# A change to a kernel

A Trainium2 kernel in Tile. Each change is traced through the code before it is run; then its result is given, and at the end why.

## The inputs

From the reference program:

~~~python
D_MODEL = 1024
BATCH = 1
SEQ = 512
DEPTH = 1
N_META = 16
D_FF = 2816
RET_HEADS = 4
RET_DK = 256
RET_DV = 512
RET_CHUNK = 128
ATT_HEADS = 8
ATT_DH = 128
IDX_HEADS = 8
IDX_DH = 64
TOPK_MAX = 256
DSA_QBLOCK = 32
ROPE_THETA = 10000.0
EPS = 1e-6
RET_QK = RET_HEADS * RET_DK
RET_V = RET_HEADS * RET_DV
ATT_W = ATT_HEADS * ATT_DH
IDX_Q = IDX_HEADS * IDX_DH
IN_SPLITS = (RET_QK, RET_QK, RET_V, RET_V, ATT_W, ATT_W, ATT_W, IDX_Q, IDX_DH, IDX_HEADS, D_MODEL, D_MODEL)
D_IN = sum(IN_SPLITS)
kernel_name = 'hybrid_retention_dsa_macaron'
_drawn_inputs = setup_inputs
def setup_inputs(seed: int = 0) -> dict:
    key = jax.random.key(seed)
    ks = jax.random.split(key, 16)
    f32 = jnp.float32
    def dense(k, fan_in, fan_out):
        return jax.random.normal(k, (DEPTH, fan_in, fan_out), f32) * fan_in ** -0.5
    def gain(k, shape):
        return 1.0 + 0.02 * jax.random.normal(k, shape, f32)
    return {
        'x': jax.random.normal(ks[0], (BATCH, SEQ, D_MODEL), f32),
        'meta_tokens': jax.random.normal(ks[1], (N_META, D_MODEL), f32),
        'ffn1_norm': gain(ks[2], (DEPTH, D_MODEL)),
        'ffn1_w_gate': dense(ks[3], D_MODEL, D_FF),
        'ffn1_w_up': dense(ks[4], D_MODEL, D_FF),
        'ffn1_w_down': dense(ks[5], D_FF, D_MODEL),
        'mix_norm': gain(ks[6], (DEPTH, D_MODEL)),
        'w_in': dense(ks[7], D_MODEL, D_IN),
        'w_ret_out': dense(ks[8], RET_V, D_MODEL),
        'w_att_out': dense(ks[9], ATT_W, D_MODEL),
        'w_mix_out': dense(ks[10], D_MODEL, D_MODEL),
        'ffn2_norm': gain(ks[11], (DEPTH, D_MODEL)),
        'ffn2_w_gate': dense(ks[12], D_MODEL, D_FF),
        'ffn2_w_up': dense(ks[13], D_MODEL, D_FF),
        'ffn2_w_down': dense(ks[14], D_FF, D_MODEL),
        'final_norm': gain(ks[15], (D_MODEL,)),
    }
def setup_inputs(seed=0):
    import zlib
    import numpy as np
    out = dict(_drawn_inputs(seed))
    spreads = {}
    factors = {'ffn1_norm': 5.001, 'mix_norm': 3.563, 'ffn2_norm': 7.467, 'final_norm': 2.86}
    for name, (base, spread) in spreads.items():
        noise = np.random.default_rng([zlib.crc32(name.encode()), seed]).standard_normal(out[name].shape)
        drawn = base * np.exp(spread * noise) if base else spread * noise
        out[name] = __import__('jax').numpy.asarray(drawn.astype(out[name].dtype))
    for name, factor in factors.items():
        out[name] = (out[name] * factor).astype(out[name].dtype)
    return out
~~~

## The kernel

This version passes the check below. Parts that the changes do not touch are left out, as marked.

~~~python
import math
from contextlib import ExitStack
import numpy as np
import concourse.bass as bass
import concourse.tile as tile
from concourse import mybir
from concourse.masks import make_identity
from concourse._compat import with_exitstack
F32 = mybir.dt.float32
F32R = mybir.dt.float32r
AF = mybir.ActivationFunctionType
ALU = mybir.AluOpType
PSUM = bass.MemoryType.PSUM
DRAM = bass.MemoryType.DRAM
P = 128
D = 1024
KD = D // P
S = 512
NM = 16
T = S + NM
TX = 576
WPAD = 64
# ... lines 23 to 27 left out
DK = 256
# ... lines 29 to 37 left out
OFF_RQ, OFF_RK, OFF_RV, OFF_RG = 0, 1024, 2048, 4096
OFF_AQ, OFF_AK, OFF_AV = 6144, 7168, 8192
OFF_IQ, OFF_IK, OFF_GR, OFF_GA = 9216, 9728, 9800, 10824
# ... lines 41 to 43 left out
def _constants():
    pos = np.arange(T, dtype=np.float32)
    rope = np.zeros((3, 2, P, T), np.float32)
    for i, d in enumerate((64, 128, 256)):
# ... lines 48 to 51 left out
        cos = np.tile(np.cos(ang), (reps, 1))
        sin = np.tile(np.sin(ang), (reps, 1))
        if d < 256:
            sign = np.where((np.arange(P) % d) < d // 2, -1.0, 1.0)
            sin = sin * sign[:, None]
        rope[i, 0] = cos.astype(np.float32)
        rope[i, 1] = sin.astype(np.float32)
# ... lines 59 to 68 left out
def kernel_body(ctx: ExitStack, tc: tile.TileContext, x, meta, g1, wg1, wu1, wd1, gm,
# ... lines 70 to 73 left out
    wg1, wu1, wd1, w_in = wg1[0], wu1[0], wd1[0], w_in[0]
    w_ro, w_ao, w_mo = w_ro[0], w_ao[0], w_mo[0]
    wg2, wu2, wd2 = wg2[0], wu2[0], wd2[0]
    ctx.enter_context(tc.manual_schedule(engines={mybir.EngineType.PE}))
    def pool(name, bufs=1, space=None, side=None):
        kw = {} if space is None else {"space": space}
        if side is not None:
            kw["side"] = side
        return tc.tile_pool(name=name, bufs=bufs, reuse_waits="tile", **kw)
    cpool = ctx.enter_context(tc.tile_pool(name="cpool", bufs=1))
    xpool = ctx.enter_context(tc.tile_pool(name="xpool", bufs=1))
    wpool = ctx.enter_context(tc.tile_pool(name="wpool", bufs=2))
    dpool = ctx.enter_context(tc.tile_pool(name="dpool", bufs=1, space=DRAM))
# ... lines 87 to 95 left out
    def split(src, hi, lo, eng=nc.vector):
        nc.scalar.activation(hi, src, AF.Copy)
        eng.tensor_tensor(lo, src, hi.bitcast(F32), ALU.subtract)
    def split_gain(src, gain, hi, lo):
        ins = nc.scalar.activation(hi, src, AF.Identity, scale=gain)
# ... lines 101 to 103 left out
    def load_w(src, nk, n):
        raw = wpool.tile([P, 2048], F32, tag="raw", name="raw", bufs=2)
# ... lines 106 to 116 left out
    def mm3(outs, w, xs, nk, first=True, last=True, onto=False):
# ... lines 118 to 124 left out
    class Cols:
        def __init__(self, src, c0, n, nk=KD, step=2):
            self.src, self.c0, self.n, self.nk, self.step = src, c0, n, nk, step
            self.at, self.raw = 0, None
        def next_at(self, i):
            self.at = i
        def next(self):
            i = self.at
            self.at += 1
            j = i % self.step
            if j == 0:
                n = min(self.step, self.n - i) * P
                c = self.c0 + i * P
                self.raw = load_w(self.src[: self.nk * P, c : c + n], self.nk, n)
            return split_w(self.raw[:, :, j * P : (j + 1) * P])
    xs_now = {}
    def new_x(k, at=0):
# ... lines 142 to 147 left out
    REAL = slice(NM, T)
# ... lines 149 to 153 left out
    tp = {}
    def tmp():
        if tp.get("make"):
            return tp["make"]()
        return tp["pool"].tile([P, T], F32, tag="tmp", name="tmp", bufs=tp["bufs"])
# ... lines 159 to 165 left out
    def rstd_of(col, n, dim, dst, sp, psum, tail):
# ... lines 167 to 181 left out
        ps = psum()
        for c0 in range(0, n, S):
            cs = slice(c0, min(c0 + S, n))
# ... lines 185 to 188 left out
    def wide(n):
        return -(-n // 64) * 64
    def add_square(h, ssum, first, tpool, n=T, bufs=2, eng=nc.gpsimd):
# ... lines 192 to 201 left out
    vst = dpool.tile([6, P, 4, 4, P], F32, name="vst")
    vd = dpool.tile([6, 2, P, P], F32, name="vd")
    fq = dpool.tile([P, 4, S], F32, name="fq")
    fs = dpool.tile([P, 4, S], F32, name="fs")
    fk = dpool.tile([2, P, T], F32, name="fk")
    gd = dpool.tile([2 * KD, P, S], F32, name="gd")
    def gap(p, n):
        nc.gpsimd.memset(p.tile([P, n], F32, tag=f"gap{n}", name="gap"), 0.0)
# ... lines 210 to 216 left out
    def steps_through(steps):
# ... lines 218 to 221 left out
        def upper(i):
            if i < len(steps):
                v = steps[i][1]()
                n, c = v.shape[1:]
                at = (*steps[i], w_at[0])[3]
# ... lines 227 to 244 left out
    class Sevens:
# ... lines 246 to 251 left out
        def room(self, name):
            return self.rooms.tile([P, 4, self.th], F32, tag=name, name=name, bufs=2)
        def token_sums(self, p):
            self.tt = [p.tile([P, 2, 4, self.width], F32R, tag=f"t{c}", name=f"t{c}") for c in "hl"]
# ... lines 256 to 308 left out
        def seven(self, src_w, f, take, soon=False):
# ... lines 310 to 318 left out
            def pre2():
                raw = d["raw"]
# ... lines 321 to 323 left out
            def pre3():
                raw, s = d["raw"], d["s"]
# ... lines 326 to 359 left out
        def pair_steps(self, f, soon):
            d, th = {}, self.th
            def take_gate(i, ps, other):
                if i == 0:
                    d["g"], d["st"] = self.room("g"), self.room("st")
                g, st = d["g"], d["st"]
                if other is not None:
                    nc.vector.tensor_tensor(g[:, i], ps[:, :th], other, ALU.add)
                if i == 1:
                    self.behind.append(lambda: nc.scalar.activation(st[:, 0:2], g[:, 0:2], AF.Silu))
                elif i == 2:
                    self.behind.append(lambda: nc.scalar.activation(st[:, 2], ps[:, :th], AF.Silu))
                elif i == 3:
                    nc.scalar.activation(st[:, 3], g[:, 3], AF.Silu)
            def take_up(i, ps, other):
                if i == 0:
                    d["u"] = self.room("g")
                u, st = d["u"], d["st"]
                tiles = u.rearrange("p (a b) t -> p a (b t)", a=2)
                if other is not None:
                    nc.vector.tensor_tensor(u[:, i], ps[:, :th], other, ALU.add)
# ... lines 381 to 386 left out
                    nc.vector.tensor_tensor(u[:, 2], ps[:, :th], st[:, 2], ALU.mult)
                    self.hidden(f, tiles[:, 1], (1,))()
                else:
                    nc.scalar.activation(u[:, 2], ps[:, :th], AF.Copy)
# ... lines 391 to 402 stand in the diff
        st_pool = sts.enter_context(pool("st"))
        banks = sts.enter_context(pool("stps", 4, PSUM))
        mm_pools, mm_count = [gps, gps], [0]
        def pair_tile(name):
            i = mm_count[0]
            mm_count[0] += 1
# ... lines 409 to 415 stand in the diff
        def gains_in(i, n):
# ... lines 417 to 423 stand in the diff
        idle = st_pool.tile([P, 512], F32R, tag="idle", name="idle")
        nc.vector.memset(idle.bitcast(F32), 1.0)
        half = (slice(0, D // 2), slice(D // 2, D))
        xt = [st_pool.tile([n, D], F32, tag=f"xt{b}", name=f"xt{b}") for b, (_, n) in enumerate(bounds)]
        def load_x(b, cs):
            t0, n = bounds[b]
            if b == 0:
                nc.scalar.dma_start(xt[0][:NM, cs], meta[:, cs])
                nc.sync.dma_start(xt[0][NM:, cs], x[0 : P - NM, cs])
            else:
                nc.sync.dma_start(xt[b][:, cs], x[t0 - NM : t0 - NM + n, cs])
        def load_first(raw, i, ks):
            src = wg1[:, i * P : (i + 1) * P].rearrange("(k p) c -> p k c", p=P)
            nc.sync.dma_start(raw[:, ks], src[:, ks])
        first_raw = [wpool.tile([P, 2048], F32, tag="raw", name="raw", bufs=2)[:, : KD * P]
                     .rearrange("p (k c) -> p k c", k=KD) for _ in range(2)]
        lo, hi = slice(0, 4), slice(4, 8)
        for cs, ks in zip(half, (lo, hi)):
            for b in range(2):
                load_x(b, cs)
            load_first(first_raw[0], 0, ks)
        load_first(first_raw[1], 1, slice(0, KD))
        for b in range(2, 5):
            load_x(b, slice(0, D))
# ... lines 448 to 460 left out
        def taken(t, i):
            ps, hs, w, ks = t
            xh, xl = xs(ks[i])
            split_gain(ps[:, i * w : (i + 1) * w], gains[:, 0, ks[i] : ks[i] + 1], xh[:, hs], xl[:, hs])
        def kept(t, on_act):
            ps, hs, w, ks = t
            n = len(ks)
            k = slice(ks[0] % 4, ks[-1] % 4 + 1, 2) if n > 1 else slice(ks[0] % 4, ks[0] % 4 + 1)
            dst = hT4[ks[0] // 4][:, k, hs]
# ... lines 470 to 474 left out
        def new_w():
            return [wpool.tile([P, 1024 + WPAD], F32R, tag=n, name=n, bufs=3)[:, w_at[0] : w_at[0] + 1024]
                    .rearrange("p (k c) -> p k c", k=KD) for n in ("whi", "wlo")]
        def gate_part(i, h, ks, which=(0, 1, 2)):
            o, sl = halves(pss[i], CUT0)[0][h]
            w = first_ws[i]
            for k in ks:
                xh, xl = xs(k)
                for j in which:
                    a, m = ((w[0], xh), (w[0], xl), (w[1], xh))[j]
                    nc.tensor.matmul(o, a[:, k, :], m[:, sl], start=k == 0 and j == 0, stop=k == KD - 1 and j == 2)
        def square(b):
# ... lines 487 to 493 stand in the diff
        with tc.manual_schedule(engines={mybir.EngineType.PE, mybir.EngineType.Activation, mybir.EngineType.DVE}):
            pss = [pair_tile("psg"), pair_tile("psg")]
            keep_busy(10)
# ... lines 497 to 501 left out
            def weights(i, ks):
                split(first_raw[i][:, ks], first_ws[i][0][:, ks], first_ws[i][1][:, ks])
            first = [turned(0, (0, 2)), turned(0, (1, 3))]
            taken(first[0], 0)
            taken(first[1], 0)
# ... lines 507 to 510 left out
            first += [turned(0, (4, 6)), turned(0, (5, 7))]
            gate_part(0, 0, (0, 1), (2,))
            taken(first[0], 1)
            taken(first[1], 1)
# ... lines 515 to 518 left out
            taken(first[2], 0)
# ... lines 520 to 579 left out
        tp.update(pool=nrms.enter_context(pool("nrm", 1, side="right")), bufs=3)
        with tc.manual_schedule(engines=BUSY):
# ... lines 582 to 590 left out
            raw = load_w(wg1[:, 2 * P : 4 * P], KD, 2 * P)
# ... lines 592 to 608 left out
            raw = load_w(wu1[:, 2 * P : 4 * P], KD, 2 * P)
# ... lines 610 to 626 left out
        def down(f0, nf, taken_by):
            raws = {}
            steps = []
# ... lines 630 to 654 left out
        steps = down(0, 4, keep_sums)
# ... lines 656 to 661 left out
        n_busy = len(steps)
        steps += down(groups[-1], 6, leave_tokens)
        dv = {}
        first, second = slice(0, 2 * P), slice(2 * P, 4 * P)
# ... lines 666 to 675 left out
        def room(name):
            return dv["pool"].tile([P, 1024], F32, tag="rm", name=name, bufs=4)
        def place(tag):
            return dv["pool"].tile([P, 4, S], F32, tag=tag, name=tag)
        def out_tile():
            return dv["pool"].tile([P, T], F32, tag="ev", name="ev", bufs=2)
# ... lines 682 to 685 left out
        def normed_out(i):
            ps, r = early_ps[i], R2[:, early[i][1]]
            if i > 6:
                t = out_tile()
                nc.vector.tensor_tensor(t, ps, r, ALU.mult)
                nc.gpsimd.dma_start(fk[i - 7], t)
                return
            t = dv["q"][:, i, :NL] if i < 4 else dv["s"][:, i - 4, :]
            nc.vector.tensor_tensor(t, ps, r, ALU.mult)
            if i == 3:
                nc.gpsimd.dma_start(fq[:, :, :NL], dv["q"][:, :, :NL])
            if i > 3:
                nc.gpsimd.dma_start(fs[:, i - 4, :], t)
# ... lines 699 to 711 left out
        def split_xn(ks, sl):
            for k in ks:
                split(hT[k][:, sl], *(t[:, sl] for t in xs(k)))
        def early_step(i):
            c0, sl = early[i]
# ... lines 717 to 742 left out
        def beside_3():
            for i in range(3):
                normed_out(i)
            units[0].load("21")
        def beside_4():
            normed_out(3)
            with_norm(range(4))
        def beside_5():
            normed_out(4)
            with_norm(range(4, 8))
            for j in range(2):
                nc.gpsimd.tensor_copy(xlast[:, 4 * j : 4 * j + 4, :NM], hT4[j][:, :, S:])
            add_ts(1, bq[1, 2], bq[1, 1])
            units[0].load("22")
        def beside_6():
            normed_out(5)
# ... lines 759 to 761 left out
        def beside_7():
            normed_out(6)
            add_ts(4, bq[2, 1], ts[2])
            add_ts(3, bq[2, 2], bq[1, 2])
            split_ts(3)
        def beside_8():
            for k in range(KD):
                new_x(k, XO)
# ... lines 770 to 776 stand in the diff
        class Values:
            PRODUCTS = [("11", "B11", "X"), ("12", "B21", "Z"), ("s2", "T2", "X"), ("s1", "T1", "Y"),
                        ("21", "T3", "X"), ("12", "B22", "Y"), ("22", "T4", "X")]
            def __init__(self, u, c0):
                self.u, self.c0, self.q, self.d = u, c0, {}, {}
            def load(self, n):
                r0, c0 = (int(n[1]) - 1) * 4 * P, self.c0 + (int(n[0]) - 1) * S
                t = self.q[n] = place(f"w{n}")
                for j in (0, 2):
                    rows = slice(r0 + j * P, r0 + (j + 2) * P)
                    nc.sync.dma_start(t[:, j : j + 2], w_in[rows, c0 : c0 + S].rearrange("(k p) c -> p k c", p=P))
            def sums(self, n, j):
# ... lines 789 to 792 left out
                if n == 1:
                    nc.vector.tensor_tensor(s1_, a21, a22, ALU.add)
                    nc.vector.tensor_tensor(s2_, s1_, a11, ALU.subtract)
                elif n == 3:
                    nc.vector.tensor_tensor(a21, a11, a21, ALU.subtract)
                else:
                    nc.vector.tensor_tensor(a12, a12, s2_, ALU.subtract)
            def tokens(self, name, k, t):
                if name[0] == "T":
# ... lines 802 to 827 left out
            def steps(self, nxt, beside):
# ... lines 829 to 831 left out
                def step(i):
                    n, name, bank_ = self.PRODUCTS[i // 2]
                    j, onto = i % 2 * 2, i // 2 in (2, 4, 5, 6)
                    def pre():
                        if i in early_sums:
                            self.sums(*early_sums[i])
                    def run(w, lower):
                        if i in (0, 6):
                            t_ = mm_tile(f"psv{bank_}")
                            d[bank_] = [t_[:, :S], t_[:, S:]]
                            d[bank_ + "w"] = t_
                        if i == 2:
                            d["Z"] = [sm_tile("psvZ") for _ in range(2)]
                        for t in range(2):
                            for k in range(2):
                                xh, xl = self.tokens(name, j + k, t)
                                for m, (a, b) in enumerate(((xh, w[0]), (xl, w[0]), (xh, w[1]))):
                                    nc.tensor.matmul(d[bank_][t], a, b[:, k, :], start=not onto and j + k + m == 0,
                                                     stop=j + k == 3 and m == 2, skip_group_check=onto)
                            if t == 0:
                                lower()
                        if i == 2:
                            self.last_tokens()
                        if i in (1, 5, 7):
                            d[i] = room("part")
                            nc.scalar.activation(self.by_columns(d[i]), self.by_tokens(d[bank_ + "w"]), AF.Copy)
                        if i == 3:
                            for t in range(2):
                                r = self.by_columns(d[1])[:, t]
                                nc.vector.tensor_tensor(r, d["Z"][t].rearrange("p (c d) -> p c d", c=4), r, ALU.add)
                            self.leave(0, 0, d[1])
                        if i == 9:
                            self.take("X", d[7])
                            self.leave(1, 1, d[7])
                        if i == 11:
                            self.take("Y", d[5])
                            self.leave(0, 1, d[5])
                        if i == 13:
                            r = room("part")
                            nc.scalar.activation(self.by_columns(r), self.by_tokens(d["Xw"]), AF.Copy)
                            self.leave(1, 0, r)
                        if i in beside:
                            beside[i]()
                        if nxt and i in after:
                            nxt.load(after[i])
                    return (pre, lambda: q[n][:, j : j + 2], run, XO)
                return [step(i) for i in range(14)]
        def gate_step(c0, i):
            raw = {}
            def pre():
                raw[0] = load_w(w_in[:, c0 : c0 + P], KD, P)
            def run(w, lower):
# ... lines 884 to 890 stand in the diff
        first_rg = []
        def rg_step(i):
            def pre():
                if i == 0:
                    early_raw["rg"] = load_w(w_in[:, OFF_RG : OFF_RG + 2 * P], KD, 2 * P)
            def run(w, lower):
                ps = sm_tile("psrg")
                mm3([(ps, REAL)], w, xs, KD)
                lower()
                first_rg.append(ps)
            return (pre, lambda: early_raw["rg"][:, :, i * P : (i + 1) * P], run, 0)
# ... lines 902 to 909 stand in the diff
            nc.vector.tensor_tensor(pr[:, 0, :], halves(psus[0])[1], st[0], ALU.mult)
            lower = s1.hidden(2, pr[:, 0, :], (0,))
            lower_t()
            lower()
            next(pipe)
            next(pipe)
            nc.vector.tensor_tensor(pr[:, 1, :], halves(psus[1])[1], st[1], ALU.mult)
            lower = s1.hidden(2, pr[:, 1, :], (1,))
            next(pipe)
            lower()
            next(pipe)
            plain_ps.close()
            s1.banks = bankst.enter_context(pool("f1banks", 8, PSUM))
            next(pipe)
            s1.split_t(2)
            s1.add_t(3, s1.quarter(2, 2), s1.quarter(1, 2))
            next(pipe)
            s1.split_t(3)
            next(pipe)
# ... lines 929 to 931 left out
            next(pipe)
            s1.split_x(range(4, 8), one)
            next(pipe)
            s1.add_t(4, s1.quarter(2, 1), s1.ts[2])
            for _ in range(3):
                next(pipe)
            s1.split_x(range(4, 8), two)
            s1.split_t(4)
            for _ in range(n_busy - 8):
# ... lines 941 to 948 stand in the diff
    def rope_tables(i, mp):
        c = mp.tile([P, T], F32, tag="cos", name="cos", bufs=1)
        s = mp.tile([P, T], F32, tag="sin", name="sin", bufs=1)
        nc.scalar.dma_start(c, rope[i, 0])
        nc.scalar.dma_start(s, rope[i, 1])
        return c, s
    def rope_swap(ps, cos, sin, half, n):
        a, b = tmp(), tmp()
        av, bv = a[:, :n], b[:, :n]
        for r in range(0, P, 2 * half):
            lo, hi = slice(r, r + half), slice(r + half, r + 2 * half)
            nc.scalar.activation(bv[hi], ps[lo], AF.Copy)
            nc.scalar.activation(bv[lo], ps[hi], AF.Copy)
        nc.vector.tensor_tensor(av, ps, cos, ALU.mult)
        nc.gpsimd.tensor_tensor(b[:, :n], b[:, :n], sin, ALU.mult)
        nc.vector.tensor_tensor(a[:, :n], a[:, :n], b[:, :n], ALU.add)
        return a[:, :n]
    sel = ExitStack()
    bp = sel.enter_context(pool("bp", 1, side="right"))
# ... lines 968 to 971 left out
    gap(bp, 8)
    ixs = ExitStack()
    ix = ixs.enter_context(pool("ix", 1, side="right"))
    def proj_real(cols, name):
        w = cols.next()
        ps = sm_tile(name)
        mm3([(ps, REAL)], w, xs, KD)
        return ps
    def proj_all(cols, name):
        w = cols.next()
        parts, ps = halves(mm_tile(name))
# ... lines 983 to 986 left out
    cosi, sini = (ix.tile([P, S], F32, tag=t, name=t) for t in ("cos", "sin"))
# ... lines 988 to 994 left out
    cos, sin = rope_tables(2, rtab)
# ... lines 996 to 1022 left out
    def index_steps():
# ... lines 1024 to 1028 left out
        for j in (3, 2, 1):
            n = P * (j + 1)
            for h0 in range(0, IH, 2):
                qh, ql = iq[h0 // 2]
                qs = slice((j - 1) * P, j * P)
                pair = [sm_tile("pssc") for _ in range(2)]
                for i, (a, b) in enumerate(((qh, ikh), (qh, ikl), (ql, ikh))):
                    for ps, r in zip(pair, (0, 64)):
                        nc.tensor.matmul(ps[:, :n], a[r : r + 64, qs], b[r : r + 64, :n], start=i == 0, stop=i == 2)
                rels = [tmp() for _ in pair]
                for rel, ps in zip(rels, pair):
                    nc.scalar.activation(rel[:, :n], ps[:, :n], AF.Relu)
                for h, rel in enumerate(rels, h0):
                    nc.vector.scalar_tensor_tensor(
                        score[j], rel[:, :n], wt[:, j, h : h + 1],
                        caus[:, S - n :] if h == 0 else score[j], ALU.mult, ALU.add)
                yield
    def select_steps():
# ... lines 1047 to 1049 left out
        for j in (3, 2, 1):
            for _ in range(TOPK // 8):
# ... lines 1052 to 1056 left out
    TR = 2 * 32 + NM
    def stacked(p, name, n):
        t = p.tile([P, n], F32R, tag=name, name=name)
        nc.gpsimd.memset(t[:TR].bitcast(F32), 0.0)
# ... lines 1061 to 1069 stand in the diff
    def place_tails(i):
        for r, part in ((0, 0), (32, 0), (64, 1)):
            nc.gpsimd.dma_start(tp["v"][r : r + NM].bitcast(F32).rearrange("q (c d) -> q c d", c=4),
                                vd[i, part].rearrange("(c q) d -> q c d", q=32)[:NM])
    def split_rows(src, t, order):
        nc.scalar.activation(t[:NM], src, AF.Copy)
        at = [32 * i for i in range(1, 3) if order[i] == "h"][0]
# ... lines 1077 to 1083 stand in the diff
        w = cols.next()
        ps = mm_tile("psgate")[:, :S] if wide else sm_tile("psgate")
        mm3([(ps, REAL)], w, xs, KD)
        t = gp.tile([P, S], F32, tag=tag, name="gate", bufs=2)
        nc.scalar.activation(t, ps, AF.Sigmoid)
# ... lines 1089 to 1101 stand in the diff
                nc.vector.tensor_tensor(t[:, :n], ps_, tb, ALU.mult)
# ... lines 1103 to 1118 stand in the diff
                w = cols.next()
                ps = sm_tile("psro")
                mm3([(ps, slice(0, S))], w, lambda k: o[k], DV // P)
                waiting.append((c, ps))
                if next(norm, None):
                    continue
                for d, ps in waiting:
                    if h == 0:
                        ins = nc.vector.tensor_tensor(acc_r[d], ps, rn, ALU.mult)
                    else:
                        t = tmp()
                        ins = nc.vector.tensor_tensor(t[:, :S], ps, rn, ALU.mult)
                        nc.gpsimd.tensor_tensor(acc_r[d], acc_r[d], t[:, :S], ALU.add)
                waiting.clear()
                step(ins)
        def step(after=None):
            if after is None:
                next(bg[0], None)
                return
            with tc.issue_after(after.ins):
                next(bg[0], None)
        def decayed(rq, rk, u):
            prob = []
            for kb in range(5):
# ... lines 1143 to 1145 left out
                ks = slice(kb * P, kb * P + kn)
# ... lines 1147 to 1153 left out
                if kb < 4:
                    ph = rt.tile([P, wide(n)], F32R, tag=f"ph{kb}", name="ph")[:, :n]
                    pl = rt.tile([P, wide(n)], F32R, tag=f"pl{kb}", name="pl")[:, :n]
                    split(t[:, :n], ph, pl)
                    prob.append((ph, pl))
                else:
                    split_rows(t[:NM, :NM], tp["p"][:, :NM], "hlh")
            return prob
        def weighted(ps, vb, prob):
# ... lines 1163 to 1167 left out
            nc.tensor.matmul(ps[:, KQ[4] :], vb[2], tp["p"][:TR, :NM], start=False, stop=True)
        def weigh(c, vb, sg, prob, ssum, o):
            ps = sm_tile("pspv")
            weighted(ps, vb, prob)
            add_square(ps, ssum, c == 0, rt, S, 1)
            t = tmp()
            nc.vector.tensor_tensor(t[:, :S], ps, sg, ALU.mult)
            oh, ol = (part[:, c, :] for part in parts)
            split(t[:, :S], oh, ol)
            o.append((oh, ol))
        bg = [iter(())]
        last_weigh = last_norm = last_out = None
        for h in range(RH + 1):
            if h == RH:
# ... lines 1182 to 1187 stand in the diff
                cols = Cols(w_in, OFF_RK + h * DK, 2)
                ka = proj_all(cols, "psrk")
                next(norm, None)
                step()
                kb_ = proj_all(cols, "psrk")
                next(norm, None)
# ... lines 1194 to 1216 stand in the diff
                qa = proj_real(cols, "psrq")
                step()
# ... lines 1219 to 1239 stand in the diff
                bg[0] = index_steps()
                cg.next_at(2)
            pend = None
# ... lines 1243 to 1254 stand in the diff
                if c:
                    weigh(*pend, prob, ssum, o)
                pend = (c, vs[c], sg)
            rn = rt.tile([P, S], F32, tag="rn", name="rn")
            last_weigh = lambda a=(*pend, prob, ssum, o): weigh(*a)
            last_norm = lambda psum, ssum=ssum, rn=rn: rstd_steps(ssum, S, DV, rn, rt, psum)
            last_out = lambda *n, a=(h, o, rn): ret_out(*a, *n)
        for _ in bg[0]:
            pass
        for c, t in enumerate(gates):
            gate_acc(2 + c, t)
        for c in range(2):
            t = rt.tile([P, S], F32, tag="ossum", name="gate", bufs=2)
# ... lines 1268 to 1273 stand in the diff
        mm3([(ps, REAL)], ga.next(), xs, KD)
        t = tp["pool"].tile([P, S], F32, tag="gate", name="gate", bufs=2)
        nc.scalar.activation(t, ps, AF.Sigmoid)
        return t
    with pool("ao") as ao:
# ... lines 1279 to 1285 stand in the diff
            for j in range(4):
                wj = min(P * (j + 2), T)
                pj = at.tile([P, wj], F32, tag=f"pj{j}", name=f"pj{j}")
                if j < 3:
                    nc.gpsimd.memset(pj[:, NM + P * (j + 1) :], 0.0)
                prob.append(pj)
            tails(at, 48)
            cq, ck = (Cols(w_in, o_, AH, step=1) for o_ in (OFF_AQ, OFF_AK))
            scale = DH**-0.5
            def proj_q():
                w = cq.next()
                ps = sm_tile("psaq")
                mm3([(ps, REAL)], w, xs, KD)
                y = rope_swap(ps, cos[:, REAL], sin[:, REAL], 64, S)
                q = [at.tile([P, S], F32R, tag=f"aq{i}", name="aq") for i in range(2)]
                split(y, q[0], q[1])
                return q
            def proj_k():
                w = ck.next()
                parts, ps = halves(mm_tile("psak"))
                mm3(parts, w, xs, KD)
                y = rope_swap(ps, cos, sin, 64, T)
# ... lines 1308 to 1315 stand in the diff
                        ps = sm_tile("psS")
                        outs = [(ps[:, : max(n, 256)], slice(0, max(n, 256)))]
                        sv = ps[:, :n]
                    else:
                        outs, sv = halves(mm_tile("psS3"))
                    for i, (a, b) in enumerate(((q[0], k[0]), (q[0], k[1]), (q[1], k[0]))):
                        for o_, sl in outs:
                            nc.tensor.matmul(o_, a[:, qs], b[:, sl], start=i == 0, stop=i == 2)
                    s = tmp()
                    m = at.tile([P, 4], F32, tag="stat", name="stat", bufs=8)
                    nc.vector.tensor_tensor_reduce(s[:, :n], sv, bias[j], 1.0, MARK, ALU.add,
                                                   ALU.max, m[:, 0:1])
                    nc.vector.tensor_scalar(m[:, 1:2], m[:, 0:1], -scale, None, ALU.mult)
                    nc.scalar.activation(prob[j][:, :n], s[:, :n], AF.Exp, bias=m[:, 1:2], scale=scale,
                                         accum_out=m[:, 2:3])
                    nc.vector.reciprocal(m[:, 3:4], m[:, 2:3])
                    nc.vector.tensor_scalar(prob[j][:, :n], prob[j][:, :n], m[:, 3:4], None, ALU.mult)
            def transpose_p():
                parts = []
                for kb in range(4):
# ... lines 1336 to 1338 left out
                    if kb == 3:
                        nc.tensor.transpose(ps[:NM, 0:P], prob[3][:, 4 * P : T], ident)
                    n = S - KQ[kb]
                    ph = at.tile([P, wide(n)], F32R, tag=f"pth{kb}", name="pth")[:, :n]
                    pl = at.tile([P, wide(n)], F32R, tag=f"ptl{kb}", name="ptl")[:, :n]
                    split(ps[:, KQ[kb] :], ph, pl)
                    parts.append((ph, pl))
                split_rows(ps[:NM, P - NM : P], tp["p"][:, :NM], "hlh")
                return parts
            def weigh_v(h, parts, v):
                ps = mm_tile("psao")[:, :S]
                weighted(ps, v, parts)
                split(ps, *ao_parts[h])
            def wide_gate():
                if gr.at < gr.n:
                    gate_acc(KD - gr.n + gr.at, gate(gr, at, wide=True))
                else:
# ... lines 1356 to 1379 stand in the diff
        with pool("ou") as ou:
            tp.update(pool=ou, bufs=3)
            sa = []
            n_left = ga.at + 1
            while ga.at < ga.n:
                sa.append(gate_a(sm_tile("psga")))
            cols = Cols(w_ao, 0, KD)
            for c in range(KD):
                w = cols.next()
                ps = sm_tile("psat")
                mm3([(ps, slice(0, S))], w, lambda k: ao_parts[k], KD)
                if c < n_left:
                    t = ou.tile([P, S], F32, tag="sa", name="sa", bufs=3)
                    nc.scalar.dma_start(t, gd[KD + c])
                else:
                    t = sa[c - n_left]
                nc.vector.tensor_tensor(t, ps, t, ALU.mult)
                nc.vector.tensor_tensor(t, t, acc_r[c], ALU.add)
                mh = mgp.tile([P, S], F32R, tag=f"mh{c}", name="mh")
                ml = mgp.tile([P, S], F32R, tag=f"ml{c}", name="ml")
                split(t, mh, ml)
                mg.append((mh, ml))
    hpool = ctx.enter_context(pool("hpool", 1))
# ... lines 1403 to 1406 left out
    s2.sums = ctx.enter_context(pool("sums2", 1))
    with pool("om") as ou:
        tp.update(pool=ou, bufs=3)
# ... lines 1410 to 1415 left out
        cols = Cols(w_mo, 0, KD)
# ... lines 1417 to 1447 left out
        for _ in norm:
# ... lines 1449 to 1454 left out
    with pool("hid2") as hidp, pool("f2ps", 8, PSUM) as f2ps, ExitStack() as later:
# ... lines 1456 to 1464 left out
        with tc.manual_schedule(engines=BUSY):
# ... lines 1466 to 1468 left out
            raw = load_w(wg2[:, 2 * P : 4 * P], KD, 2 * P)
# ... lines 1470 to 1480 left out
            raw = load_w(wu2[:, 2 * P : 4 * P], KD, 2 * P)
# ... lines 1482 to 1500 left out
        def down(f0, nf, n, taken_by):
            d = {}
            steps = []
            for at in range(n):
                c, k0 = divmod(at * 2, nf)
                def pre(at=at, c=c, k0=k0):
                    if at % 2 == 0:
                        d["raw"] = wpool.tile([P, 2048], F32, tag="raw", name="raw", bufs=2).rearrange("p (k c) -> p k c", k=4)
# ... lines 1509 to 1530 left out
        def finish(b, c):
            p, sums, hg = fin["p"], fin["sums"], fin["hg"]
            cs = slice(c * 512, (c + 1) * 512)
# ... lines 1534 to 1550 left out
        steps = down(0, 4, 4, keep)[0]
# ... lines 1552 to 1557 left out
        n_busy = len(steps)
        last_steps, last = down(groups[-1], 6, 4, finish)
        steps += last_steps
        pipe = steps_through(steps)
# ... lines 1562 to 1585 left out
        fp = fin["p"] = later.enter_context(pool("f2"))
# ... lines 1587 to 1590 left out
        for _ in pipe:
            pass
        f0 = groups[-1]
        raw = load_w(wd2[(f0 + 2) * P : (f0 + 6) * P, S:], 4, 512)
# ... lines 1595 to 1610 left out
def kernel(**inputs):
# ... lines 1612 to 1617 left out
    for name, a in given.items():
        arrays[f"in_{name}_dram"] = a
        args.append(nc.dram_tensor(f"in_{name}_dram", a.shape, mybir.dt.from_np(a.dtype), kind="ExternalInput").ap())
    for i, (shape, dtype) in enumerate(_OUTS):
        dt = mybir.dt.from_np(np.dtype(dtype))
        args.append(nc.dram_tensor(f"out_{i}_dram", shape, dt, kind="ExternalOutput").ap())
# ... lines 1624 to 1627 left out
~~~

## The check

Each version is built for the chip and then run in the instruction-level simulator with its race detector on. The run must end, and the outputs must be finite and agree with the reference within bounds. A version can fail by a data race, a semaphore race, a deadlock, NaN or inf, wrong values, a read of memory that it has not written, or a refusal by the build. The simulator fills memory that was never written with NaN and refuses most reads of bytes that still belong to an earlier tile. Tile gives a tile its slot at its first write; tiles of one tag take their slots in the order in which the code first writes them, while other ready work may be reordered; a deadlock over slots is found when the kernel is built. The race detector takes semaphore waits and drains, with what follows from them, as order. Queue order serves between TensorE's matmuls and transposes, except in the row-tile case below; on another engine it does not order a compute instruction's write after an earlier compute instruction's read, whatever the distance. It also counts as data races, when nothing orders them, two engines on one PSUM bank and 32-partition quadrant, reads included; two matmuls from different row tiles of one tiling mode into one bank and quadrant; and two Pool instructions in which different Q7 cores both read or both write the same 16 partitions, the cores being counted from each operand's start partition. A wait on an engine's compute instruction covers its earlier compute instructions. Most reads of SBUF or PSUM bytes last written under another tensor's name are refused, padding included.

## Change 1, to the kernel above

~~~diff
--- before.py
+++ after.py
@@ -391,12 +391,15 @@
                     nc.vector.tensor_tensor(u, u, st, ALU.mult)
                     self.behind.append(lambda: self.behind.append(self.hidden(f, tiles)))
             return self.seven(self.wg, f, take_gate) + self.seven(self.wu, f, take_up, soon)
+    GAP1 = 152
     mixps, mx = ExitStack(), {}
     def sm_tile(name):
         return mx["sm"].tile([P, S], F32, tag="sm", name=name)
     def mm_tile(name):
         return mx["mm"].tile([P, 1024], F32, tag="mm", name=name)
-    with pool("f1") as fp, ExitStack() as later:
+    f1s = ExitStack()
+    fp = f1s.enter_context(pool("f1"))
+    with ExitStack() as later:
         plain_ps = ExitStack()
         gps = plain_ps.enter_context(pool("gps", 2, PSUM))
         sts = ExitStack()
@@ -409,7 +412,7 @@
             return mm_pools[i % len(mm_pools)].tile([P, 1024], F32, tag="mm", name=name)
         def bank(name):
             return banks.tile([P, S], F32, tag="bank", name=name)
-        grow = [fp.tile([KD * n, P], F32, tag=f"grow{n}", name="grow") for n in (1, 2)]
+        grow = [st_pool.tile([KD * n, P], F32, tag=f"grow{n}", name="grow") for n in (1, 2)]
         nc.scalar.dma_start(grow[0], g1.rearrange("(k p) -> k p", p=P))
         for i, g in enumerate((gm, g2)):
             nc.gpsimd.dma_start(grow[1][i * KD : (i + 1) * KD, :], g.rearrange("(k p) -> k p", p=P))
@@ -417,7 +420,8 @@
             pg = bank("psgt")
             nc.tensor.transpose(pg[:, : n * KD], grow[n - 1], ident[: n * KD, : n * KD])
             nc.vector.tensor_copy(gains[:, i : i + n, :].rearrange("p a k -> p (a k)"), pg[:, : n * KD])
-        hT4 = [fp.tile([P, 4, T], F32, tag=f"hT{k}", name=f"hT{k}") for k in range(KD // 4)]
+        hall = fp.tile([P, 4352], F32, tag="hT", name="hT")
+        hT4 = [hall[:, 4 * k * T : 4 * (k + 1) * T].rearrange("p (k t) -> p k t", k=4) for k in range(KD // 4)]
         hT = [hT4[k // 4][:, k % 4, :] for k in range(KD)]
         sides = [[(0, P), (P, P)], [(2 * P, P), (3 * P, P), (4 * P, NM)]]
         bounds = [b for side in sides for b in side]
@@ -487,7 +491,7 @@
             n = bounds[b][1]
             nc.scalar.activation(junk[:n], xt[b], AF.Square, accum_out=sums[:n, b : b + 1])
         tp.update(pool=st_pool, bufs=3)
-        gap(fp, 24)
+        gap(fp, GAP1)
         sums = fp.tile([P, 5], F32, tag="sums", name="sums")
         nc.gpsimd.memset(sums, 1.0)
         junk = st_pool.tile([P, D], F32, tag="junk", name="junk")
@@ -770,7 +774,35 @@
             split_xn(range(4), first)
             normed_out(7)
         beside = [beside_0, lambda: next(dv["norm"]), beside_2, beside_3, beside_4, beside_5, beside_6, beside_7, beside_8]
-        meanwhile = {0: lambda: (split_xn(range(4, 8), first), normed_out(8)),
+        ret_k, ret_q = [], []
+        tables = []
+        def bring():
+            hall_r = fp.tile([P, 4352], F32R, tag="hT", name="rqk")
+            for at, c0, width, n in ((ret_k, 0, 576, T), (ret_q, 2304, S, S)):
+                at.extend(tuple(hall_r[:, c0 + (2 * j + i) * width :][:, :n] for j in range(2)) for i in range(2))
+            for i in range(2):
+                nc.sync.dma_start(ret_k[i][0].bitcast(F32), fk[i])
+                nc.sync.dma_start(ret_q[i][0].bitcast(F32), fs[:, 1 + i, :])
+                tables.append(out_tile())
+                nc.sync.dma_start(tables[i], rope[2, i])
+        def rope_ops(at, cols):
+            a, b = (p[0].bitcast(F32) for p in at)
+            cs, sn = (t[:, cols] for t in tables)
+            t1, t2 = (room("rope")[:, : cols.stop - cols.start] for _ in range(2))
+            tt = nc.vector.tensor_tensor
+            return [lambda: tt(t1, a, cs, ALU.mult), lambda: tt(t2, b, sn, ALU.mult),
+                    lambda: tt(t1, t1, t2, ALU.subtract), lambda: tt(t2, a, sn, ALU.mult),
+                    lambda: split(t1, *at[0]), lambda: tt(t1, b, cs, ALU.mult),
+                    lambda: tt(t2, t2, t1, ALU.add), lambda: split(t2, *at[1])]
+        def rope_beside(at, cols):
+            ops = []
+            def do(i, j):
+                if i == 0:
+                    ops.extend(rope_ops(at, cols))
+                for op in ops[i:j]:
+                    op()
+            return {2: lambda: do(0, 2), 8: lambda: do(2, 4), 10: lambda: do(4, 5), 12: lambda: do(5, 7), 13: lambda: do(7, 8)}
+        meanwhile = {10: bring, 0: lambda: (split_xn(range(4, 8), first), normed_out(8)),
                      2: lambda: split_ts(4),
                      4: lambda: split_xn(range(4, 8), slice(2 * P, T)),
                      6: lambda: split_xn(range(4), slice(2 * P, T))}
@@ -884,7 +916,7 @@
                 ps = sm_tile("psgate")
                 mm3([(ps, REAL)], w, xs, KD)
                 lower()
-                t = out_tile()[:, :S]
+                t = room("gate")[:, :S]
                 nc.scalar.activation(t, ps, AF.Sigmoid)
                 nc.gpsimd.dma_start(gd[i], t)
             return (pre, lambda: raw[0], run, 0)
@@ -902,8 +934,10 @@
         units = [Values(0, OFF_RV), Values(1, OFF_RV + 2 * S), Values(2, OFF_AV)]
         steps += [early_step(i) for i in range(len(early))]
         steps += units[0].steps(units[1], meanwhile) + [gate_step(OFF_GR, 0)]
-        steps += units[1].steps(units[2], {}) + [gate_step(OFF_GR + P, 1)]
-        steps += units[2].steps(None, {}) + [rg_step(0), rg_step(1), gate_step(OFF_GA, KD)]
+        steps += units[1].steps(units[2], rope_beside(ret_k, slice(0, T))) + [gate_step(OFF_GR + P, 1)]
+        steps += units[2].steps(None, rope_beside(ret_q, REAL))
+        n_dense = len(steps)
+        steps += [rg_step(0), rg_step(1)]
         pipe = steps_through(steps)
         with tc.manual_schedule(engines=BUSY):
             pr = s1.spare("l", "pr")
@@ -941,8 +975,8 @@
                 next(pipe)
             wss.close()
             sqp.append(sqs.enter_context(pool("sq", 1, side="right")))
-            for _ in pipe:
-                pass
+            for _ in range(n_dense - n_busy):
+                next(pipe)
         dense.close()
         tp["make"] = None
     w_at[0] = 0
@@ -1061,9 +1095,7 @@
         return t
     def tails(p, n):
         tp.update(v=stacked(p, "vtail", S), p=stacked(p, "ptail", n))
-    def load_values(i, parts):
-        raw = wpool.tile([P, 2048], F32, tag="raw", name="raw", bufs=2).rearrange("p (c t) -> p c t", c=4)
-        nc.sync.dma_start(raw, vst[i].rearrange("p c b d -> p c (b d)"))
+    def split_values(raw, parts):
         for c in (0, 2):
             split(raw[:, c : c + 2], *(p[:, c : c + 2, :] for p in parts))
         return [(parts[0][:, c, :], parts[1][:, c, :], tp["v"][:TR, c * P : (c + 1) * P]) for c in range(4)]
@@ -1077,7 +1109,7 @@
         nc.scalar.activation(t[at : at + NM], src, AF.Copy)
         at = 32 * order.index("l")
         nc.vector.tensor_tensor(t[at : at + NM], src, t[:NM].bitcast(F32), ALU.subtract)
-    accs = ExitStack()
+    accs, vrs = ExitStack(), ExitStack()
     acc_r = []
     gr = Cols(w_in, OFF_GR + 2 * P, 2)
     def gate(cols, gp, tag="gate", wide=False):
@@ -1089,13 +1121,18 @@
         return t
     def gate_acc(c, t):
         nc.gpsimd.tensor_tensor(acc_r[c], acc_r[c], t, ALU.mult)
+    def fetch_values(i, raw):
+        nc.sync.dma_start(raw, vst[i].rearrange("p c b d -> p (c b d)"))
+        return raw.rearrange("p (c t) -> p c t", c=4)
+    def vraw():
+        return vr["pool"].tile([P, 2048], F32, tag="vraw", name="vraw")
+    vr = {}
     with pool("rt") as rt:
         tp.update(pool=rt, bufs=7)
         parts = [rt.tile([P, 4, S], F32R, tag=f"vo{i}", name="vo") for i in range(2)]
         gap(rt, 16)
         tails(rt, 64)
-        def rope_pair(pa, pb, cs, sn, n, name):
-            outp = []
+        def rope_pair(pa, pb, cs, sn, n, at):
             prod = {}
             for nm, ps_, tb in (("ac", pa, cs), ("as", pa, sn), ("bc", pb, cs), ("bs", pb, sn)):
                 t = tmp()
@@ -1103,16 +1140,9 @@
                 prod[nm] = t[:, :n]
             for i, (u, v, op) in enumerate((("ac", "bs", ALU.subtract), ("bc", "as", ALU.add))):
                 nc.gpsimd.tensor_tensor(prod[u], prod[u], prod[v], op)
-                h = rt.tile([P, wide(n)], F32R, tag=f"{name}h{i}", name=f"{name}h")[:, :n]
-                l = rt.tile([P, wide(n)], F32R, tag=f"{name}l{i}", name=f"{name}l")[:, :n]
-                split(prod[u], h, l)
-                outp.append((h, l))
-            return outp
+                split(prod[u], *at[i])
+            return at
         def ret_out(h, o, rn, norm=iter(())):
-            if h == 0:
-                ixs.close()
-                ap = accs.enter_context(pool("acc", 1, side="right"))
-                acc_r.extend(ap.tile([P, S], F32, tag=f"accr{c}", name=f"accr{c}") for c in range(KD))
             cols = Cols(w_ro[h * DV : (h + 1) * DV, :], 0, KD, DV // P)
             waiting = []
             for c in range(KD):
@@ -1182,6 +1212,7 @@
                 gates = [gate(gr, rt, "sg")]
                 last_weigh()
                 gates.append(gate(gr, rt, "sg"))
+                raw = fetch_values(4, vraw())
                 last_out(last_norm(lambda: mm_tile("psn")[:, :S]))
                 break
             def keys():
@@ -1194,23 +1225,22 @@
                 return ka, kb_
             u = rt.tile([P, UW], F32, tag="u", name="u")
             cg = Cols(w_in, OFF_RG + h * DV, 4)
-            def gated(ps=None):
-                if ps is None:
-                    ps = proj_real(cg, "psrg")
+            def silu_of(ps):
                 sg = rt.tile([P, S], F32, tag="sg", name="sg", bufs=2)
-                ins = nc.scalar.activation(sg, ps, AF.Silu)
+                nc.scalar.activation(sg, ps, AF.Silu)
+                return sg
+            def gated():
+                sg = silu_of(proj_real(cg, "psrg"))
                 step()
                 return sg
             if h == 0:
-                qs = [rt.tile([P, S], F32, tag="ossum", name="qs", bufs=2) for _ in range(2)]
-                ks = [tmp() for _ in range(2)]
-                for i in range(2):
-                    nc.sync.dma_start(ks[i], fk[i])
-                    nc.scalar.dma_start(qs[i], fs[:, 1 + i, :])
                 nc.scalar.dma_start(u, decay[h])
-                sgs = [gated(ps) for ps in first_rg]
-                rq = rope_pair(*qs, cos[:, REAL], sin[:, REAL], S, "rq")
-                rk = rope_pair(*ks, cos, sin, T, "rk")
+                place_tails(0)
+                raw = fetch_values(0, wpool.tile([P, 2048], F32, tag="raw", name="raw", bufs=2))
+                for _ in pipe:
+                    pass
+                sgs = [silu_of(ps) for ps in first_rg]
+                rq, rk = ret_q, ret_k
             else:
                 nc.scalar.dma_start(u, decay[h])
                 cols = Cols(w_in, OFF_RQ + h * DK, 2)
@@ -1219,21 +1249,26 @@
                 last_weigh()
                 step()
                 qb = proj_real(cols, "psrq")
+                step()
                 norm = last_norm(lambda: sm_tile("psn"))
                 next(norm, None)
-                step()
-                rq = rope_pair(qa, qb, cos[:, REAL], sin[:, REAL], S, "rq")
-                rk = rope_pair(*keys(), cos, sin, T, "rk")
+                rq = rope_pair(qa, qb, cos[:, REAL], sin[:, REAL], S, ret_q)
+                rk = rope_pair(*keys(), cos, sin, T, ret_k)
                 step()
                 if h == 1:
                     for _ in bg[0]:
                         pass
                     bg[0] = select_steps()
+                    ixs.close()
+                    ap = accs.enter_context(pool("acc", 1, side="right"))
+                    acc_r.extend(ap.tile([P, S], F32, tag=f"accr{c}", name=f"accr{c}") for c in range(KD))
+                    vr["pool"] = vrs.enter_context(pool("vraw", 1, side="right"))
+                place_tails(h)
+                raw = fetch_values(h, vraw())
                 last_out()
-            place_tails(h)
-            vs = load_values(h, parts)
             o = []
             prob = decayed(rq, rk, u)
+            vs = split_values(raw, parts)
             ssum = rt.tile([P, S], F32, tag="ossum", name="ossum", bufs=2)
             if h == 0:
                 index_ropes()
@@ -1243,12 +1278,13 @@
             for c in range(4):
                 if h == 0:
                     ps = proj_real(cg, "psrg") if c < 2 else None
+                    if c < 2:
+                        step()
                     if c < 3:
                         weigh(c, vs[c], sgs[c], prob, ssum, o)
                         step()
-                        step()
                     if c < 2:
-                        sgs.append(gated(ps))
+                        sgs.append(silu_of(ps))
                     pend = (c, vs[c], sgs[c])
                     continue
                 sg = gated()
@@ -1268,6 +1304,7 @@
             nc.scalar.dma_start(t, gd[c])
             gate_acc(c, t)
     rtabs.close()
+    f1s.close()
     gr = Cols(w_in, OFF_GR + 4 * P, KD - 4, step=1)
     ga = Cols(w_in, OFF_GA + P, KD - 1, step=1)
     def gate_a(ps):
@@ -1279,7 +1316,7 @@
         vo = [ao.tile([P, AH, S], F32R, tag=f"vo{i}", name="vo") for i in range(2)]
         ao_parts = [(vo[0][:, c, :], vo[1][:, c, :]) for c in range(AH)]
         with pool("at") as at:
-            tp.update(pool=at, bufs=8)
+            tp.update(pool=at, bufs=7)
             cos, sin = rope_tables(1, at)
             gap(at, 32)
             prob = []
@@ -1308,8 +1345,8 @@
                 k = [at.tile([P, TX], F32R, tag=f"ak{i}", name="ak")[:, :T] for i in range(2)]
                 split(y, k[0], k[1])
                 return k
-            def scores(q, k, order=(3, 2, 1, 0)):
-                for j in order:
+            def scores(q, k):
+                for j in (2, 1, 0, 3):
                     n = NM + P * (j + 1)
                     qs = slice(j * P, (j + 1) * P)
                     if j < 3:
@@ -1356,24 +1393,28 @@
                     t = gate_a(mm_tile("psga")[:, :S])
                     nc.sync.dma_start(gd[KD + ga.at], t)
             place_tails(4)
-            vs = load_values(4, [v[:, :4, :] for v in vo])
             k, q = proj_k(), proj_q()
+            wide_gate()
             for h in range(AH):
                 more = h + 1 < AH
                 scores(q, k)
+                if h == 0:
+                    vs = split_values(raw, [v[:, :4, :] for v in vo])
+                    raw = fetch_values(5, vraw())
                 if more:
                     q, k = proj_q(), proj_k()
                 else:
                     wide_gate()
                     wide_gate()
                 pt = transpose_p()
-                if h == 1:
-                    more_vs = load_values(5, [v[:, 4:, :] for v in vo])
                 wide_gate()
                 weigh_v(h, pt, vs[h])
+                if h == 1:
+                    more_vs = split_values(raw, [v[:, 4:, :] for v in vo])
                 if h == 3:
                     place_tails(5)
                     vs += more_vs
+        vrs.close()
         mgs = ExitStack()
         mgp = mgs.enter_context(pool("mgp", 1, side="right"))
         mg = []
~~~

### Trace

**Step 1. The hunks, in order.**
- `f1` becomes a hand-closed `f1s`; `GAP1 = 152` is new.
- `grow` tiles move from `fp` to `st_pool`.
- `hT0`/`hT1` become one tile `hall`, tag `hT`, [P, 4352].
- `gap(fp, 24)` becomes `gap(fp, GAP1)`.
- New: `bring`, `rope_ops`, `rope_beside`, `tables`, `ret_k`, `ret_q`. `meanwhile` gains key 10.
- `gate_step` takes tag `rm` instead of `ev`.
- The step list gets rope work in units 1 and 2 and `n_dense`, and it drops `gate_step(OFF_GA, KD)`.
- The dense loop stops at `n_dense - n_busy`; the two `rg_step` entries run later.
- `load_values` splits into `fetch_values` and `split_values`; a `vraw` pool is new on the right side.
- `rope_pair` writes into `ret_q`/`ret_k`. `acc` opens at `h == 1`.
- Head 0 uses the early rope results and finishes `pipe`.
- `f1s.close()` stands before attention.
- `at` drops to 7 `tmp` buffers, the score order becomes 2, 1, 0, 3, one more `wide_gate()` is called, and values are fetched earlier.

**Step 2. `hall` geometry.** KD // 4 = 2. View 0 covers columns 0 to 2112 and view 1 covers 2112 to 4224, inside 4352. For `hall_r`, `ret_k` starts at 0, 576, 1152 and 1728 with 528 used in each. `ret_q` starts at 2304, 2816, 3328 and 3840 and ends at 4352. Nothing overlaps. In `f1` the two `grow` tiles leave (1024 bytes per partition), `hall` grows by 128 columns (512), and the gap grows by 128 columns (512): the net is zero.

**Step 3. Is `hT` still read when `rqk` takes its slot?** `bring` runs at unit 0 step 10. Among the printed readers are `with_norm`, the `xlast` copy in `beside_5`, and `split_xn`. The last `split_xn` calls stand at `meanwhile` keys 4 and 6. All precede key 10 in the code, and one buffer under tag `hT` makes the first DMA into `rqk` wait for release of `hall`. `fk[0]`, `fk[1]` and `fs` 1 and 2 are written by `normed_out` 7, 8, 5 and 6, the last of these at key 0. This closes on `meanwhile = {10: bring, 0: ...`.

**Step 4. Rope arithmetic.** Step 2 does t1 = a·cos and t2 = b·sin. Step 8 does t1 −= t2 and t2 = a·sin. Step 10 splits t1 over `at[0]`, whose high half held a; a's last read was at step 8. Step 12 does t1 = b·cos and t2 += t1. Step 13 splits t2 over `at[1]`, after b's last read. The results are a·cos − b·sin and b·cos + a·sin, the same as `rope_pair`. `REAL` has 512 columns, matching `ret_q`.

**Step 5. Can tag `rm`, four buffers, run out?** In unit 1 the visible first writes are d[1] at step 1, t1 and t2 at 2, d[5] at 5, d[7] at 7 and r at 13. d[7] needs d[1] to be gone; `self.leave(0, 0, d[1])` is at step 3. r has room after the leaves at 9 and 11. The gate tile follows. The body of `leave` is left out; on the printed lines there is no cycle. Tag `ev` now holds both tables until unit 2, and `gate_step` no longer asks for it, so it need not wait for one of their slots.

**Step 6. The deferred `rg` steps.** `dense.close()` comes before they run. Their printed bodies use `load_w`, `sm_tile`, `mm3` and `xs`, and nothing from `dv["pool"]`. Their fourth tuple element is 0, agreeing with `w_at[0] = 0`. The `raw` tile from `fetch_values(0, ...)` holds one of two slots until `split_values`; a weight load in between can use the other. The bodies of `steps_through` and `decayed` are partly left out.

**Step 7. Value fetches.** `vst[i]` flattens to 4·4·128 = 2048 columns, equal to `vraw`. For heads 1 to 3 the fetch precedes `last_out`, and `split_values` follows `decayed`, after the previous head's `parts` were read. Item 4 is fetched at `h == RH` and split after the first `scores`, before `weigh_v(0)`. Item 5 is fetched next and split at attention head 1, before its first use at head 4. The single `vraw` buffer is released by each split. On the right side `vrs` opens after `acc` and closes before `mgp`, so stack order is kept.

**Step 8. Who writes `gd[KD]` now?** Before the change there was:
`[rg_step(0), rg_step(1), gate_step(OFF_GA, KD)]`
`gate_step` ends in `nc.gpsimd.dma_start(gd[i], t)`, here with i = KD = 8. That stored attention gate 0. The new list has only `[rg_step(0), rg_step(1)]`, and no added line calls `gate_step` with `OFF_GA`.

The other producer is `wide_gate`. Its columns are unchanged: `ga = Cols(w_in, OFF_GA + P, KD - 1, step=1)`, which skips gate 0 and has 7 entries. It runs `t = gate_a(...)`, which calls `ga.next()` and raises `at` first, then `nc.sync.dma_start(gd[KD + ga.at], t)`.

Counting calls: one new call before the loop, one in each of 8 heads, two more in the last head, 11 in all. The first four serve `gr` (KD − 4 = 4). The remaining seven serve `ga`: the first writes `gd[8 + 1]`, a middle one (fourth) writes `gd[12]`, and the last writes `gd[15]`. `gd[8]` is not among them. The `gate_step` calls left write `gd[0]` and `gd[1]`.

**Step 9. Is `gd[8]` read?** After attention `ga.at` = 7, so `n_left = ga.at + 1` = 8, and `while ga.at < ga.n` does not run, leaving `sa` empty. In the output loop at c = 0, `c < n_left` holds and `nc.scalar.dma_start(t, gd[KD + c])` reads `gd[8]`. Before the change the count was 10 calls, `ga.at` = 6, `n_left` = 7 and one `sa` entry; `gd[8]` was read there as well, and `gate_step(OFF_GA, KD)` had written it.

In the new version `gd[8]` is DRAM pool memory that no printed line writes. The read feeds `tensor_tensor(t, ps, t, ALU.mult)`, then `mh0`/`ml0` and the whole mix product. No schedule avoids it, since the writer is absent rather than late.

**Step 10. Remaining places.** Score order 2, 1, 0, 3 writes every `prob[j]` before `transpose_p`. `rtabs.close()` precedes `f1s.close()`, after `rt` has gone. The SBUF total during `rt` cannot be formed from the printed lines; `rt` loses 4·(576 + 512)·4 = 17408 bytes of rope tiles, exactly the size of the `hall` that is kept.

**Step 11. Weighing.** The geometry, rope and value moves hold on the printed lines. The certain fault is the lost producer of attention gate 0: `gd[KD]` is loaded at c = 0 without ever having been written. Such memory is NaN-filled, so NaN would follow downstream, but the first event is the read of unwritten memory. The forecast is a failure at that load. A space refusal or slot deadlock at build is possible but not supported by the visible lines.

Verdict before the run: it reads memory that it has not written, or goes out of bounds (chance of passing: 4 in 100).

### Result

The version produced NaN or inf.

~~~text
NonfiniteError: gd_89 has 65536 nan elements, 100%
~~~

## Trying a fix

Steps 8 and 9 found this fault. The message's 65536 elements are 128·512, one whole gate slot, `gd[KD]`. The change paired the dropped step with an added `wide_gate()`, so `ga` must start at gate 0, store one slot lower and leave one gate for `sa`.

~~~diff
--- before.py
+++ after.py
@@ -1307,5 +1307,5 @@
     f1s.close()
     gr = Cols(w_in, OFF_GR + 4 * P, KD - 4, step=1)
-    ga = Cols(w_in, OFF_GA + P, KD - 1, step=1)
+    ga = Cols(w_in, OFF_GA, KD, step=1)
     def gate_a(ps):
         mm3([(ps, REAL)], ga.next(), xs, KD)
@@ -1392,5 +1392,5 @@
                 else:
                     t = gate_a(mm_tile("psga")[:, :S])
-                    nc.sync.dma_start(gd[KD + ga.at], t)
+                    nc.sync.dma_start(gd[KD + ga.at - 1], t)
             place_tails(4)
             k, q = proj_k(), proj_q()
@@ -1422,5 +1422,5 @@
             tp.update(pool=ou, bufs=3)
             sa = []
-            n_left = ga.at + 1
+            n_left = ga.at
             while ga.at < ga.n:
                 sa.append(gate_a(sm_tile("psga")))
~~~

Eleven calls still give `gr` four gates and `ga` seven, now gates 0 to 6 in `gd[8]` to `gd[14]`. `n_left` is 7, so every load has a writer, and gate 7 comes from `sa[0]`. That last gate needs a `gate` tag in `ou` again, as in the passing kernel. The failing load stood late in the program, but a wrong value or a race hidden behind the NaN remains possible. A pass is likely. Chance of passing: 88 in 100.

The patched version passed the check.

The run confirms that the three lines together remove the NaN in the simulator; the patched version was not run on a chip, and no line was tested alone. The patch cures the fault: every loaded slot has a writer, with no added order. It keeps the dropped dense step dropped and gives up nothing of the change. Putting `gate_step(OFF_GA, KD)` back before `n_dense` is another place to mend, untested.

## Why change 1 failed

The rule that decides the case is the check's: memory never written holds NaN, and a version fails by NaN or inf; here the message names `gd` itself, not an output. That the slot has no writer comes from the code. Before the change the dropped `gate_step(OFF_GA, KD)` protected these lines, because the cursor `ga` could then skip gate 0.

A chip would be harmed too: it would multiply by whatever DRAM held there (not run).

The trace in hindsight. Steps 8 and 9 decided it, and their counts hold against the code. The 17408 bytes of step 10 and the zero net of step 2 also hold. Step 11 and the verdict found the right load but named the wrong kind of failure: they expected a report of a read of unwritten memory, and the result was NaN. Step 5 leaned on the unseen body of `leave`, step 6 on `steps_through` and `decayed`, and step 10 left the space total open. The failing program built, so a build refusal or a slot deadlock was already excluded there; the rest is cleared by the pass of the patched version, in the simulator.

To carry over. When a change removes one producer of a buffer, list every index the buffer's readers load and match each to a remaining writer, counting calls and the post-increment of any cursor such as `ga.at`.
